# A change to a kernel

A Trainium2 kernel in raw Bass. Each change is traced through the code before it is run; then its result is given, and at the end why.

## The inputs

From the reference program:

~~~python
D_MODEL = 1024
BATCH = 1
SEQ = 256
DEPTH = 2
ROPE_THETA = 500000.0
NORM_EPS = 1e-6
QBLOCK = 128
N_BRANCH = 3
MLA_HEADS = 8
MLA_NOPE = 64
MLA_ROPE = 32
MLA_V = 64
MLA_Q_RANK = 384
MLA_KV_RANK = 256
HEAD_DIM = 64
PARTIAL_ROT_DIM = HEAD_DIM // 4
DIL_CONFIGS = ((128, 1), (512, 4), (2048, 16))
DIL_GROUPS = len(DIL_CONFIGS)
DIL_HEADS = 6
DIFF_HEADS = 4
D_FF = 2816
CONV_WIDTH = 3
GATE_COLS = N_BRANCH * D_MODEL
MLA_COLS = MLA_Q_RANK + MLA_KV_RANK + MLA_ROPE
DIL_COLS = DIL_GROUPS * 3 * DIL_HEADS * HEAD_DIM
DIFF_COLS = 3 * DIFF_HEADS * 2 * HEAD_DIM
IN_COLS = GATE_COLS + MLA_COLS + DIL_COLS + DIFF_COLS
SPLITS = [GATE_COLS, GATE_COLS + MLA_COLS, GATE_COLS + MLA_COLS + DIL_COLS]
MLA_OUT = MLA_HEADS * MLA_V
DIL_OUT = DIL_HEADS * HEAD_DIM
DIFF_OUT = DIFF_HEADS * 2 * HEAD_DIM
kernel_name = 'hybrid_mla_dilated_diff_encoder'
_drawn_inputs = setup_inputs
def setup_inputs(seed: int = 0) -> dict:
    key = jax.random.key(seed)
    ks = jax.random.split(key, 24)
    f32 = jnp.float32
    def nrm(k, shape, scale):
        return jax.random.normal(k, shape, f32) * scale
    def gain(k, n):
        return 1.0 + 0.02 * jax.random.normal(k, (DEPTH, n), f32)
    x = jax.random.normal(ks[0], (BATCH, SEQ, D_MODEL), f32)
    positions = jnp.arange(SEQ, dtype=jnp.int32)[None, :] + jax.random.randint(ks[1], (BATCH, 1), 0, 1024, dtype=jnp.int32)
    return {
        'x': x,
        'positions': positions,
        'attn_pre_norm': gain(ks[2], D_MODEL),
        'w_in': nrm(ks[3], (DEPTH, D_MODEL, IN_COLS), D_MODEL ** -0.5),
        'mla_q_norm': gain(ks[4], MLA_Q_RANK),
        'mla_w_uq': nrm(ks[5], (DEPTH, MLA_Q_RANK, MLA_HEADS * (MLA_NOPE + MLA_ROPE)), MLA_Q_RANK ** -0.5),
        'mla_kv_norm': gain(ks[6], MLA_KV_RANK),
        'mla_w_ukv': nrm(ks[7], (DEPTH, MLA_KV_RANK, MLA_HEADS * (MLA_NOPE + MLA_V)), MLA_KV_RANK ** -0.5),
        'diff_lambda': nrm(ks[8], (DEPTH, 4, HEAD_DIM), 0.1),
        'diff_subln': gain(ks[9], 2 * HEAD_DIM),
        'w_branch_mla': nrm(ks[10], (DEPTH, MLA_OUT, D_MODEL), MLA_OUT ** -0.5),
        'w_branch_dil': nrm(ks[11], (DEPTH, DIL_OUT, D_MODEL), DIL_OUT ** -0.5),
        'w_branch_diff': nrm(ks[12], (DEPTH, DIFF_OUT, D_MODEL), DIFF_OUT ** -0.5),
        'w_out': nrm(ks[13], (DEPTH, D_MODEL, D_MODEL), D_MODEL ** -0.5),
        'attn_post_norm': gain(ks[14], D_MODEL),
        'ffn_pre_norm': gain(ks[15], D_MODEL),
        'w_up': nrm(ks[16], (DEPTH, D_MODEL, 2 * D_FF), D_MODEL ** -0.5),
        'ffn_conv': nrm(ks[17], (DEPTH, CONV_WIDTH, 2 * D_FF), CONV_WIDTH ** -0.5),
        'w_down': nrm(ks[18], (DEPTH, D_FF, D_MODEL), D_FF ** -0.5),
        'ffn_post_norm': gain(ks[19], D_MODEL),
    }
def setup_inputs(seed=0):
    import zlib
    import numpy as np
    out = dict(_drawn_inputs(seed))
    spreads = {}
    factors = {'mla_q_norm': 8.0,
     'mla_kv_norm': 8.0,
     'ffn_post_norm': 3.623,
     'diff_lambda': 3.863,
     'diff_subln': 8.0}
    for name, (base, spread) in spreads.items():
        noise = np.random.default_rng([zlib.crc32(name.encode()), seed]).standard_normal(out[name].shape)
        drawn = base * np.exp(spread * noise) if base else spread * noise
        out[name] = __import__('jax').numpy.asarray(drawn.astype(out[name].dtype))
    for name, factor in factors.items():
        out[name] = (out[name] * factor).astype(out[name].dtype)
    return out
~~~

## The kernel

This version passes the check below. Parts that the changes do not touch are left out, as marked.

~~~python
from contextlib import ExitStack
import math
import numpy as np
import concourse.bass as bass
from concourse import mybir
F32 = mybir.dt.float32
F32R = mybir.dt.float32r
BF16 = mybir.dt.bfloat16
I32 = mybir.dt.int32
ALU = mybir.AluOpType
ACT = mybir.ActivationFunctionType
AX = mybir.AxisListType
P = 128
D = 1024
SEQ = 256
DEPTH = 2
NT = SEQ // P
KD = D // P
# ... lines 19 to 25 left out
D_FF = 2816
# ... lines 27 to 29 left out
DIFF0 = DIL0 + DIL_G * 3 * DIL_H * HD
MLA_SCALE = float(QK_M) ** -0.5
SCALE = float(HD) ** -0.5
MASKED = -(2.0 ** 100)
NB = 4
# ... lines 35 to 46 stand in the diff
    for c in range(2):
        pieces += [("mla", c, k, 4, 336) for k in (0, 4)]
    pieces += [("diff", 0, k, 4, 512) for k in (0, 4)]
    pieces += [("diff", 1, 0, 4, 512), ("uq", 0, 0, 3, 384), ("diff", 1, 4, 4, 512), ("uq", 1, 0, 3, 384)]
    pieces += [("diff", 2, 0, 4, 512), ("ukv", 0, 0, 2, 512), ("diff", 2, 4, 4, 512), ("ukv", 1, 0, 2, 512)]
# ... lines 52 to 66 left out
PIECES = plan_pieces()
NPIECE = len(PIECES)
OUT0 = PIECES.index(("out", 0, 0, 4, 512))
UP0 = PIECES.index(("up", 0, 0, 8, 256))
# ... lines 71 to 74 left out
    kind, c, k0, nk, _ = PIECES[n]
    if kind in ("uq", "ukv") or (k0 + nk == 8 and ((kind == "diff" and c < 2) or (kind == "dil" and c % 3 < 2))):
# ... lines 77 to 153 left out
def plan_tiles():
    tiles, first = [], {}
    for n, (kind, c, k0, nk, cols) in enumerate(PIECES):
# ... lines 157 to 162 left out
        order = [(h, t) for t in range(NT) for h in range(halves)] if kind == "down" else [(h, t) for h in range(halves) for t in range(NT)]
# ... lines 164 to 178 left out
    kind, c = TILES[m][0:2]
# ... lines 180 to 183 left out
def emptied(n):
# ... lines 185 to 188 left out
    return who, sum(1 for m in DONE_ORDER[:DONE_ORDER.index(n) + 1] if (TILES[m][0] in BY_DVE) == (who == "dve"))
def emptied_by_dve(m):
    return sum(1 for x in DONE_ORDER[:DONE_ORDER.index(m) + 1] if TILES[x][0] in BY_DVE)
# ... lines 192 to 197 left out
SRING = 4
TURN_BANKS = {"attn": [(0, 2), (2, 2), (4, 2), (6, 2)], "merged": [(0, 2), (2, 2), (4, 2), (6, 2)],
              "latent": [(0, 2), (2, 2), (4, 1)]}
TURN_BEFORE = {"attn": 0, "latent": 8, "merged": 11, "ffn": 15}
TURN_STEP = {"attn": 2, "latent": 1, "merged": 1, "ffn": 1}
# ... lines 203 to 209 stand in the diff
    out, rest = [], 2 * math.pi
    for _ in range(3):
        e = math.floor(math.log2(rest))
        q = 2.0 ** (e - 7)
        c = math.floor(rest / q) * q
# ... lines 215 to 219 left out
def build_trunk(nc, a, out):
    with ExitStack() as ctx:
        def sb(name, shape, dt=F32, scope=ctx):
            return scope.enter_context(nc.sbuf_tensor(name, shape, dt))
        def sem(name):
            return ctx.enter_context(nc.semaphore(name))
        sb("pad_512", [P, 96])
        x = sb("x_rows", [P, NT, D])
        hT_hi = sb("hT_hi", [P, KD, SEQ], F32R)
        hT_lo = sb("hT_lo", [P, KD, SEQ], F32R)
# ... lines 230 to 233 left out
        ident = sb("ident", [P, P])
# ... lines 235 to 246 left out
        roots = sb("roots", [P, 6])
# ... lines 248 to 264 left out
        with ExitStack() as two:
# ... lines 266 to 272 left out
            xn = sb("x_normed", [P, NT, D], scope=two)
# ... lines 274 to 286 left out
            ang = sb("ang", [P, NT, 16], scope=five)
            turns = sb("turns", [P, NT, 16], scope=five)
            inv_freq = sb("inv_freq", [P, 16], scope=five)
        with ExitStack() as four:
            conv = sb("conv_out", [P, 2, 2, 512], scope=four)
# ... lines 292 to 297 stand in the diff
        bank = [ctx.enter_context(nc.psum_tensor(f"bank{i}", [P, 512], F32)) for i in range(8)]
        S_BANK, O_BANK = (bank[4], bank[5]), bank[7]
        def t_bank(n):
            return bank[6 + n % 2] if n < N_EARLY else bank[6]
        def dil_place(i):
# ... lines 303 to 316 left out
        raw_landed = [sem(f"raw_landed{i}") for i in range(RING)]
        hi_done, lo_done, piece_used = sem("hi_done"), sem("lo_done"), sem("piece_used")
        tile_full, tile_emptied_act, tile_emptied_dve = sem("tile_full"), sem("tile_emptied_act"), sem("tile_emptied_dve")
        roped = sem("roped")
        turn_full, turn_hi, turn_emptied = sem("turn_full"), sem("turn_hi"), sem("turn_emptied")
        t_full, t_emptied = sem("t_full"), sem("t_emptied")
        score_full, max_done, exp_done, probs_ready = sem("score_full"), sem("max_done"), sem("exp_done"), sem("probs_ready")
# ... lines 324 to 330 stand in the diff
        roots_ready = sem("roots_ready")
        merged_ready = sem("merged_ready")
        post_squares, x_ready = sem("post_squares"), sem("x_ready")
        conv_mid, conv_done = sem("conv_mid"), sem("conv_done")
        gelu_done, g_ready, g_hi_done, g_lo_done = sem("gelu_done"), sem("g_ready"), sem("g_hi_done"), sem("g_lo_done")
        gain_landed = sem("gain_landed")
        x_landed = sem("x_landed")
        positions_landed, parameters_landed, par_turned = sem("positions_landed"), sem("parameters_landed"), sem("par_turned")
        attn_gain_landed = sem("attn_gain_landed")
        lambda_landed = sem("lambda_landed")
        ident_ready, distance_ready, class_ready, masks_ready = sem("ident_ready"), sem("distance_ready"), sem("class_ready"), sem("masks_ready")
        angles, tables, lam_sums, lam_exps = sem("angles"), sem("tables"), sem("lam_sums"), sem("lam_exps")
        seeded = sem("seeded")
        par_ready, out_landed = sem("par_ready"), sem("out_landed")
        slot_claimed, key_claimed = sem("slot_claimed"), sem("key_claimed")
# ... lines 346 to 350 left out
        def weight_source(l, kind, c, k0, nk, cols):
            if kind in ("mla", "diff", "dil", "gate"):
                c0 = {"mla": MLA0 + 336 * c, "diff": DIFF0 + 512 * c, "dil": DIL0 + 384 * c, "gate": 512 * c}[kind]
                src = a["w_in"]
            elif kind == "uq":
                src, c0 = a["mla_w_uq"], 384 * c
            elif kind == "ukv":
                src, c0 = a["mla_w_ukv"], 512 * c
            elif kind in ("bmla", "bdil", "bdiff"):
                src, c0 = a["w_branch_" + kind[1:]], 0
            elif kind == "out":
                src, c0 = a["w_out"], 512 * c
            elif kind == "up":
                src, c0 = a["w_up"], (c % 2) * D_FF + 256 * (c // 2)
            else:
                src, c0, k0 = a["w_down"], 0, 2 * c
# ... lines 367 to 375 left out
        def own_order2(cols):
            return cols.rearrange("p (c j r) -> p c r j", c=2, r=4)
        def by_class2(cols):
            return cols.rearrange("p (c r j) -> p c r j", c=2, r=4)
        def class_rows(dram):
            view = dram[0].rearrange("(j r) d -> r j d", r=4)
            return [(slice(64 * (r % 2), 64 * (r % 2) + 64), r // 2, view[r]) for r in range(4)]
        def wait_tile(eng, l, m):
            if m in GROUP_END:
                eng.wait_ge(piece_used, l * NPIECE + (RING + GROUP_END[m] + 1))
# ... lines 386 to 392 stand in the diff
            return bank[((4, 5, 6, 7), (2, 3, 4, 5))[t][k // 2]][:, (k % 2) * P:(k % 2 + 1) * P]
        def store_rows(eng, r_odd):
            for t in range(NT):
                for h in range(2):
                    s = slice(h * 512, h * 512 + 512)
                    part, t_of, dst = class_rows(out)[2 * t + r_odd]
                    eng.wait_ge(x_ready, X_START + 8 * DEPTH - 4 + 2 * t + h + 1)
# ... lines 400 to 402 left out
        def _(sp):
# ... lines 404 to 406 left out
            for l in range(DEPTH):
                for n, piece in enumerate(PIECES):
                    if l or n >= RING:
                        sp.wait_ge(lo_done, l * NPIECE + (n + 1))
# ... lines 411 to 416 left out
                    sp.dma_start(cut(raw, n), weight_source(l, *piece)).then_inc(raw_landed[n % RING], 16)
# ... lines 418 to 420 left out
        def _(pool):
# ... lines 422 to 463 left out
            def root(l, key, squared, count, first):
# ... lines 465 to 471 left out
                nc.gpsimd.tensor_tensor(roots[:, j:j + 1], mean_squares[:, j:j + 1], minus_half[:], ALU.pow).then_inc(roots_ready, 1)
            for l in range(DEPTH):
# ... lines 474 to 476 left out
                nc.gpsimd.tensor_tensor(half_rstd, rstd_attn, half[:].broadcast_to([P, 2]), ALU.mult).then_inc(rstd_done, 1)
# ... lines 478 to 485 left out
                for n in DONE_ORDER:
                    kind, c, _, t = TILES[n]
                    if kind == "mla" and c == 1:
# ... lines 489 to 491 left out
                        if t == NT - 1:
                            pool.drain()
                            pool.wait_ge(latent_means, l + 1)
                            nc.gpsimd.tensor_tensor(inverse_roots[:, 0:4], mean_eps[:, 0:4], minus_half[:].broadcast_to([P, 4]), ALU.pow).then_inc(latent_roots, 1)
# ... lines 496 to 518 left out
        def _(act):
# ... lines 520 to 533 left out
            def split_hi(l, n):
                nk, cols = PIECES[n][3:5]
                act.wait_ge(raw_landed[n % RING], (l * (NPIECE // RING) + (n // RING + 1)) * 16)
                act.wait_ge(piece_used, l * NPIECE + (n + 1))
                nc.scalar.activation(w_hi[:, n % RING, 0:nk * cols], raw[:, n % RING, 0:nk * cols], ACT.Copy).then_inc(hi_done, 1)
            def empty_tile(l, n):
# ... lines 540 to 543 left out
                src = bank[n % NB]
# ... lines 545 to 569 left out
            def empty_t(l, key):
# ... lines 571 to 589 left out
                elif what == "tp":
# ... lines 591 to 593 left out
                    else:
                        pair, qt, part = dil_place(i)
# ... lines 596 to 600 left out
                    if 8 <= i < 16:
                        nc.scalar.activation(probsT[:, slot, 0:2, :].rearrange("p k (t q) -> p t k q", t=2),
                                             T_BANK[:].rearrange("p (t k q) -> p t k q", t=2, k=2), ACT.Copy).then_inc(t_emptied, 1)
                    else:
                        nc.scalar.activation(probsT[:, slot, :, qt * P:qt * P + P], T_BANK[:].rearrange("p (b q) -> p b q", b=4),
                                             ACT.Copy).then_inc(t_emptied, 1)
                else:
                    nc.scalar.activation(diff_o[:, i, :], T_BANK[:], ACT.Copy, scale=par_all[:, l, G_SUB:G_SUB + 1]).then_inc(t_emptied, 1)
                    act.wait_ge(t_emptied, BASE + l * NTB + (n + 1))
                    nc.scalar.activation(diff_oT[:, 0, :, i * P:i * P + P], diff_o[:, i, :].rearrange("p (h q) -> p h q", h=4),
                                         ACT.Copy).then_inc(diff_hi, 1)
            def empty_turn(l, what):
# ... lines 613 to 616 left out
                for b, (k0, nk) in enumerate(TURN_BANKS[what]):
# ... lines 618 to 622 left out
                    act.wait_ge(turn_full, l * NTURN + m)
                    src = bank[4 + b]
# ... lines 625 to 633 left out
            def ffn_hi(l, t, pairs):
                for pair in pairs:
                    act.wait_ge(turn_full, l * NTURN + (TURN_BEFORE["ffn"] + FFN_FULL.index((t, pair)) + 1))
                    for k in (2 * pair, 2 * pair + 1):
                        last = nc.scalar.activation(tile_tokens(hT_hi[:, k, :], t), turned_bank(t, k).rearrange("p (h j) -> p j h", h=2), ACT.Copy,
                                                    scale=par_all[:, l, PRE_F + k:PRE_F + k + 1])
                    last.then_inc(turn_hi, 1)
            def begin_hi(l, t, pairs):
                for pair in pairs:
                    act.wait_ge(turn_full, l * NTURN + (4 * t + pair + 1))
                    for k in (2 * pair, 2 * pair + 1):
# ... lines 645 to 650 stand in the diff
                for t in range(NT):
                    last = nc.scalar.activation(xn[:, t, :], x[:, t, :], ACT.Square, scale=1.0 / 32, accum_out=ss[:, 2 * t:2 * t + 1])
                last.then_inc(squares, 1)
            def post_square(l, which, t, h):
                wait_tile(act, l, post_tile(which, t, h))
                nc.scalar.activation(xn[:, t, h * 512:h * 512 + 512], bank[post_tile(which, t, h) % NB][:], ACT.Square, scale=1.0 / 32,
                                     accum_out=ss[:, 4 + 2 * t + h:5 + 2 * t + h]).then_inc(post_squares, 1)
            def pre_square(l, t):
                for h in range(2):
                    act.wait_ge(x_ready, l * 8 + (X_START + 2 * t + h + 1))
                    last = nc.scalar.activation(xn[:, t, h * 512:h * 512 + 512], x[:, t, h * 512:h * 512 + 512], ACT.Square, scale=1.0 / 32,
                                                accum_out=ss[:, 2 * t + h:2 * t + h + 1])
                    last.then_inc(ffn_squares, 1)
            for l in range(DEPTH):
                for step in STEPS:
                    what = step[0]
                    if what == "pre":
                        if l:
                            split_hi(l, 2)
# ... lines 670 to 674 left out
                        if l == 0:
                            lambda_exps()
                    elif what == "turn" and (l == 0 or step[1] != "attn"):
                        empty_turn(l, step[1])
                    elif what == "mid":
# ... lines 680 to 691 stand in the diff
                            split_hi(l + 1, 1)
                        for t in range(NT):
                            for h in range(2):
                                post_square(l, 1, t, h)
                        if l + 1 < DEPTH:
                            begin_hi(l + 1, 0, range(4))
                            begin_hi(l + 1, 1, range(4))
                    elif what == "latent":
                        for t in range(NT):
                            act.wait_ge(tile_emptied_act, l * N_ACT + 4)
                            nc.scalar.activation(xn[:, t, 0:Q_RANK], mla_seq[:, t, 0:Q_RANK], ACT.Square,
                                                 accum_out=ss[:, 2 * t:2 * t + 1])
                            nc.scalar.activation(xn[:, t, 512:512 + KV_RANK], mla_seq[:, t, Q_RANK:Q_RANK + KV_RANK], ACT.Square,
# ... lines 705 to 725 left out
                    elif what == "pv":
                        g = step[1]
                        if g < 4 or g >= 8:
                            act.wait_ge(o_full, l * NPV + (g + 1))
                            if g < 4:
                                nc.scalar.activation(mla_oT[:, g, 0, :], O_BANK[:, 0:SEQ], ACT.Copy).then_inc(o_hi, 1)
                            else:
                                nc.scalar.activation(dil_oT[:, g - 8, 0, :], O_BANK[:, 0:SEQ], ACT.Copy).then_inc(o_hi, 1)
                    elif what == "w":
                        n = step[1]
                        kind, c, k0, nk, cols = PIECES[n]
                        if n + 2 < NPIECE and n != UP0 - 1 and (l == 0 or n):
                            split_hi(l, n + 2)
                        if kind == "out" and c == 0 and k0 == 4:
                            for t in range(NT):
# ... lines 741 to 762 stand in the diff
                                empty_tile(l, m)
            store_rows(act, 1)
        @block.vector
        def _(dve):
            V = nc.vector
            V.sem_inc(lo_done, RING)
            for started in (tile_emptied_dve, conv_done, o_emptied):
                V.sem_inc(started, BASE)
            V.sem_inc(x_ready, X_START)
# ... lines 772 to 776 left out
            V.tensor_copy(par_all[:, :, PRE_A:PRE_A + 8], bank[0][:, 0:16].rearrange("p (l c) -> p l c", l=DEPTH)).then_inc(par_ready, 1)
            dve.drain()
            def rope_angles():
# ... lines 780 to 803 left out
                V.tensor_scalar(turns[:], turns[:], math.pi / 2, None, ALU.add).then_inc(angles, 1)
            def other_classes():
# ... lines 806 to 810 left out
                V.tensor_scalar(other_class, other_class, 0.0, MASKED, ALU.is_gt, ALU.mult).then_inc(class_ready, 1)
# ... lines 812 to 818 left out
            def lambda_sums():
# ... lines 820 to 822 left out
                V.tensor_reduce(lam_sum[:], lam_prod[:], AX.X, ALU.add).then_inc(lam_sums, 1)
# ... lines 824 to 829 left out
            def split_lo(l, n):
                nk, cols = PIECES[n][3:5]
                s = slice(0, nk * cols)
                dve.wait_ge(hi_done, l * NPIECE + (n + 1))
                V.tensor_tensor(w_lo[:, n % RING, s], raw[:, n % RING, s], w_hi[:, n % RING, s].bitcast(F32), ALU.subtract).then_inc(lo_done, 1)
            def empty_turn(l, what):
                for b, (k0, nk) in enumerate(TURN_BANKS[what]):
# ... lines 837 to 841 left out
                    dve.wait_ge(turn_hi, l * NTURN + m)
                    src = bank[4 + b]
                    if what == "merged":
                        last = V.scalar_tensor_tensor(out=hT_lo[:, k0:k0 + 2, :], in0=src[:].rearrange("p (k q) -> p k q", k=2), scalar=0.5,
                                                      in1=hT_hi[:, k0:k0 + 2, :].bitcast(F32), op0=ALU.mult, op1=ALU.subtract)
                    else:
                        hi, lo = (latT_hi, latT_lo) if what == "latent" else (hT_hi, hT_lo)
                        g0 = {"attn": PRE_A, "latent": G_Q}[what]
                        for k in range(nk):
                            last = V.scalar_tensor_tensor(out=lo[:, k0 + k, :], in0=src[:, k * SEQ:(k + 1) * SEQ],
                                                          scalar=par_all[:, l, g0 + k0 + k:g0 + k0 + k + 1],
                                                          in1=hi[:, k0 + k, :].bitcast(F32), op0=ALU.mult, op1=ALU.subtract)
                    last.then_inc(turn_emptied, TURN_STEP[what])
            def ffn_lo(l, t, pair):
                dve.wait_ge(turn_hi, l * NTURN + (TURN_BEFORE["ffn"] + FFN_HI.index((t, pair)) + 1))
                for k in (2 * pair, 2 * pair + 1):
                    last = V.scalar_tensor_tensor(out=tile_tokens(hT_lo[:, k, :], t), in0=turned_bank(t, k).rearrange("p (h j) -> p j h", h=2),
# ... lines 859 to 870 stand in the diff
                    for k in (2 * pair, 2 * pair + 1):
                        cols = slice(t * P, (t + 1) * P)
                        last = V.scalar_tensor_tensor(out=hT_lo[:, k, cols], in0=begun_bank(t, k), scalar=par_all[:, l, PRE_A + k:PRE_A + k + 1],
                                                      in1=hT_hi[:, k, cols].bitcast(F32), op0=ALU.mult, op1=ALU.subtract)
                    last.then_inc(turn_emptied, 1)
            def negmax_of(l, p):
# ... lines 877 to 881 left out
                for i in (2 * p, 2 * p + 1):
# ... lines 883 to 887 left out
                    else:
                        qt = dil_place(i)[1]
                        V.tensor_tensor_reduce(out=probs[:, b, :], in0=S_BANK[b][:], in1=mask[:, qt, :], scale=-1.0, scalar=3.0e38,
                                               op0=ALU.add, op1=ALU.min, accum_out=negmax[:, 2 * b:2 * b + 1]).then_inc(max_done, 1)
# ... lines 892 to 915 left out
            def empty_o(l, g):
                if g < 4:
                    dve.wait_ge(o_hi, l * 7 + (g + 1))
                    V.tensor_tensor(mla_oT[:, g, 1, :], O_BANK[:, 0:SEQ], mla_oT[:, g, 0, :].bitcast(F32), ALU.subtract).then_inc(o_emptied, 1)
# ... lines 920 to 923 left out
                else:
                    pair = g - 8
                    dve.wait_ge(o_hi, l * 7 + (5 + pair))
                    V.tensor_tensor(dil_oT[:, pair, 1, :], O_BANK[:, 0:SEQ], dil_oT[:, pair, 0, :].bitcast(F32), ALU.subtract).then_inc(o_emptied, 1)
# ... lines 928 to 935 left out
                if g == 7:
                    dve.drain()
                    V.tensor_scalar(mean_eps[:, 0:8], ss[:, 0:8], 1.0 / P, EPS, ALU.mult, ALU.add).then_inc(head_means, 1)
            def normalise_heads(l):
                dve.wait_ge(head_roots, l + 1)
                for t in range(NT):
                    rows = diff_o[:, t, :].rearrange("p (h d) -> p h d", h=4)
                    V.tensor_tensor(rows, rows, inverse_roots[:, 4 * t:4 * t + 4].rearrange("p (h o) -> p h o", o=1).broadcast_to([P, 4, P]),
                                    ALU.mult).then_inc(diff_rows, 1)
            def pre_attn(l):
                dve.wait_ge(squares, l + 1)
                V.tensor_scalar(mean_eps[:, 0:2], ss[:, 0:4:2], EPS, None, ALU.add).then_inc(attn_means, 1)
            def post_gained(l, which, t, h):
# ... lines 949 to 951 left out
                V.tensor_tensor(post_scratch(which, t)[:, s], bank[m % NB][:], post_gain[:, s], ALU.mult).then_inc(tile_emptied_dve, 1)
            def post_scratch(which, t):
                return square_ffn[:] if which else merged[:, t, :]
            def post_add(l, which, t):
# ... lines 956 to 958 left out
                for h in range(2):
                    s = slice(h * 512, h * 512 + 512)
                    V.scalar_tensor_tensor(out=x[:, t, s], in0=post_scratch(which, t)[:, s], scalar=roots[:, j:j + 1], in1=x[:, t, s],
                                           op0=ALU.mult, op1=ALU.add).then_inc(x_ready, 1)
            def empty_branch(l, n):
                kind = PIECES[n][0]
                f = first_of(n)
                for m in range(f, f + 4):
# ... lines 967 to 970 left out
                    if kind == "bmla":
                        V.scalar_tensor_tensor(out=merged[:, t, s], in0=gates[:, t, g0:g0 + 512], scalar=1.0, in1=bank[m % NB][:],
                                               op0=ALU.add, op1=ALU.mult).then_inc(tile_emptied_dve, 1)
                    else:
                        gs = gates[:, t, g0:g0 + 512]
                        V.scalar_tensor_tensor(out=gs, in0=gs, scalar=1.0, in1=bank[m % NB][:],
                                               op0=ALU.add, op1=ALU.mult).then_inc(tile_emptied_dve, 1)
# ... lines 978 to 981 left out
            for l in range(DEPTH):
                for step in STEPS:
# ... lines 984 to 997 left out
                        empty_turn(l, step[1])
                        if step[1] == "merged":
                            split_lo(l, OUT0 + 1)
                    elif what == "mid":
# ... lines 1002 to 1014 stand in the diff
                            split_lo(l + 1, 1)
                        for t in range(NT):
                            dve.drain()
                            if t == 0:
# ... lines 1019 to 1046 left out
                    elif what == "td":
                        t = step[1]
                        dve.wait_ge(diff_hi, l * 2 + (t + 1))
                        V.tensor_tensor(diff_oT[:, 1, :, t * P:t * P + P], diff_o[:, t, :].rearrange("p (h q) -> p h q", h=4),
                                        diff_oT[:, 0, :, t * P:t * P + P].bitcast(F32), ALU.subtract).then_inc(diff_lo, 1)
                    elif what == "w":
                        n = step[1]
                        kind, c, k0, nk, cols = PIECES[n]
                        if n + 2 < NPIECE and n not in (OUT0 - 1, UP0 - 1) and (l == 0 or n):
                            split_lo(l, n + 2)
                        if kind in ("bmla", "bdiff", "bdil") and k0 + nk == K_TOTAL[kind]:
                            empty_branch(l, n)
                        elif kind == "out" and c == 0 and k0 == 4:
                            dve.wait_ge(gain_landed, (l * 2 + 1) * 16)
                            for t in range(NT):
# ... lines 1062 to 1072 stand in the diff
                            for j in range(2):
                                ch = 22 * b + 2 * u + j
                                o = j * SEQ
# ... lines 1076 to 1088 stand in the diff
            pe.sem_inc(piece_used, RING)
            pe.wait_ge(ident_ready, 1)
            def keep_clock(steps, into):
                for _ in range(steps):
                    PE.transpose(into, ident[:], ident[:])
            keep_clock(WARM_UP, bank[7][:, 0:P])
            pe.wait_ge(attn_gain_landed, 16)
            for l in range(DEPTH):
                last = PE.transpose(bank[0][:, 8 * l:8 * l + 8], par_rows[0:8, 3 * DEPTH + l, :], ident[0:8, 0:8])
            last.then_inc(par_turned, 1)
            keep_clock(WARM_UP_LOAD, bank[7][:, 0:P])
# ... lines 1100 to 1107 left out
            def passes(dst, lhs, rhs_hi, rhs_lo, start, stop):
                PE.matmul(dst, lhs[1], rhs_hi, start=start, stop=False)
                PE.matmul(dst, lhs[0], rhs_lo, start=False, stop=False)
                return PE.matmul(dst, lhs[0], rhs_hi, start=False, stop=stop)
# ... lines 1112 to 1128 left out
            def wait_turned(l, kind, c, k):
# ... lines 1130 to 1133 left out
                pe.wait_ge(turn_emptied, l * NTURN + (TURN_BEFORE[what] + TURN_STEP[what] * (kk // 2 + 1)))
            def use_first(n):
                hi, lo = cut(w_hi, n), cut(w_lo, n)
                k0, cols = PIECES[n][2], PIECES[n][4]
                left = [(k0 + k, t) for k in range(4) for t in range(NT)]
                if n == 0:
# ... lines 1140 to 1145 left out
                    pe.wait_ge(lo_done, 1 + RING)
# ... lines 1147 to 1149 left out
                else:
                    pe.wait_ge(lo_done, n + 1 + RING)
# ... lines 1152 to 1156 left out
                last.then_inc(piece_used, 1)
            def use_piece(l, n):
# ... lines 1159 to 1162 left out
                kind, c, k0, nk, cols = PIECES[n]
                if n in JOINED:
                    return
                parts = [n - 1, n] if n - 1 in JOINED else [n]
                hi, lo = cut(w_hi, n), cut(w_lo, n)
                pe.wait_ge(lo_done, l * NPIECE + (n + 1 + RING))
# ... lines 1169 to 1183 stand in the diff
                width = cols // halves
                if kind == "down":
                    f = NTILE - 4
                    pe.wait_ge(g_lo_done, l * NU + (c + 1))
                    start, stop = c == 0, c == NU - 1
                else:
                    f = first_of(n)
                    start, stop = PIECES[parts[0]][2] == 0, k0 + nk == K_TOTAL[kind]
                if kind == "bmla" or kind == "bdil":
                    pe.wait_ge(o_emptied, BASE + l * NPV + (4 if kind == "bmla" else NPV))
                if kind == "bdiff":
                    pe.wait_ge(diff_lo, l * 2 + 2)
                for m in range(f, f + NT * halves):
                    h, t = TILES[m][2:4]
                    if start:
                        if m >= NB:
# ... lines 1200 to 1202 left out
                            else:
                                pe.wait_ge(tile_emptied_dve, BASE + l * N_DVE + count)
                        else:
                            pe.wait_ge(tile_emptied_dve, BASE + l * N_DVE + 0)
                    for part in parts:
                        hi, lo = cut(w_hi, part), cut(w_lo, part)
# ... lines 1209 to 1216 left out
                        if m == f + NT * halves - 1:
                            last.then_inc(piece_used, 1)
                    if stop and m not in GROUP_END:
                        last.then_inc(tile_full, 1)
            def begin(l):
                pe.wait_ge(conv_done, BASE + l * 2 * NU)
                def turn_x(t):
                    for k in range(KD):
                        if k % 4 == 0:
                            pe.wait_ge(x_ready, l * 8 + (2 * t + k // 4 + 1))
                        if t == 1 and k in (4, 6):
                            pe.wait_ge(turn_emptied, l * NTURN + (k // 2 - 2 + 1))
# ... lines 1229 to 1231 left out
                def part(n, t):
                    hi, lo = cut(w_hi, n), cut(w_lo, n)
                    k0, cols = PIECES[n][2], PIECES[n][4]
                    pe.wait_ge(lo_done, l * NPIECE + (n + 1 + RING))
                    if n == 0:
                        pe.wait_ge(tile_emptied_dve, BASE + l * N_DVE - 3 + t)
                    for k in range(4):
                        if k % 2 == 0:
                            pe.wait_ge(turn_emptied, l * NTURN + (4 * t + (k0 + k) // 2 + 1))
# ... lines 1241 to 1246 left out
                part(0, 1).then_inc(piece_used, 1)
                part(1, 1).then_inc(piece_used, 1)
            def turn(l, what):
                before = TURN_BEFORE[what]
                if what == "attn":
                    pe.wait_ge(conv_done, BASE + l * 2 * NU)
                else:
                    pe.wait_ge(turn_emptied, l * NTURN + before)
# ... lines 1255 to 1257 left out
                if what == "merged":
                    pe.wait_ge(o_emptied, BASE + l * NPV + NPV)
                    pe.wait_ge(t_emptied, BASE + l * NTB + NTB)
                banks = TURN_BANKS[what]
                if what == "merged" or (what == "attn" and l == 0):
                    order = [(b, t) for b in range(len(banks)) for t in range(NT)]
                else:
                    order = [(b, t) for t in range(NT) for b in range(len(banks))]
                for b, t in order:
# ... lines 1267 to 1270 left out
                    if b % 2 == 0:
                        if what == "attn":
                            pe.wait_ge(x_landed, 16 * 4)
                            pe.wait_ge(x_ready, l * 8 + (2 * t + h + 1))
# ... lines 1275 to 1277 left out
                    for k in range(nk):
                        last = PE.transpose(bank[4 + b][:, k * SEQ + t * P:k * SEQ + t * P + P],
                                            rows[:, t, (k0 + k) * P:(k0 + k + 1) * P], ident[:])
                    if t == NT - 1:
                        last.then_inc(turn_full, TURN_STEP[what])
                if what in WAITS and (l or what != "attn"):
                    keep_clock(WAITS[what][NT], bank[3][:, 0:P])
            def turn_ffn(l, t):
# ... lines 1286 to 1295 stand in the diff
                n = T_OF[key]
                pe.wait_ge(t_emptied, BASE + l * NTB + (max(n - 1, 0) if n < N_EARLY else n))
                if key == ("tq", 0):
                    pe.wait_ge(turn_emptied, l * NTURN + TURN_BEFORE["merged"])
                return t_bank(n)
            def wait_heads(l, i):
# ... lines 1302 to 1308 left out
                pe.wait_ge(t_emptied, BASE + l * NTB + (last + 1))
            def scores(l, p):
# ... lines 1311 to 1332 left out
                else:
                    pair, qt = dil_place(2 * p)[0:2]
# ... lines 1335 to 1343 left out
            def products(l, g):
                last_turned = 2 * g + 1 if g < 8 else 16 + 4 * (g - 8) + 3
                pe.wait_ge(t_emptied, BASE + l * NTB + (T_OF[("tp", last_turned)] + 1))
                if g == 0:
                    pe.wait_ge(turn_emptied, l * NTURN + TURN_BEFORE["merged"])
                pe.wait_ge(o_emptied, BASE + l * NPV + g)
# ... lines 1350 to 1362 left out
                else:
                    pair = g - 8
# ... lines 1365 to 1427 left out
    kind, c = PIECES[n][0:2]
# ... lines 1429 to 1449 left out
~~~

## The check

Each version is built for the chip and then run in the instruction-level simulator with its race detector on. The run must end, and the outputs must be finite and agree with the reference within bounds. A version can fail by a data race, a semaphore race, a deadlock, NaN or inf, wrong values, a read of memory that it has not written, or a refusal by the build. The simulator fills memory that was never written with NaN and refuses most reads of bytes that still belong to an earlier tile. The race detector takes semaphore waits and drains, with what follows from them, as order. Queue order serves between TensorE's matmuls and transposes, except in the row-tile case below; on another engine it does not order a compute instruction's write after an earlier compute instruction's read, whatever the distance. It also counts as data races, when nothing orders them, two engines on one PSUM bank and 32-partition quadrant, reads included; two matmuls from different row tiles of one tiling mode into one bank and quadrant; and two Pool instructions in which different Q7 cores both read or both write the same 16 partitions, the cores being counted from each operand's start partition. A wait on an engine's compute instruction covers its earlier compute instructions. Most reads of SBUF or PSUM bytes last written under another tensor's name are refused, padding included.

## Change 1, to the kernel above

~~~diff
--- before.py
+++ after.py
@@ -35,12 +35,12 @@
 X_START = 4
 BASE = 1
 WAITS = {"attn": (4, 14, 22)}
-MID_WAIT = 24
+MID_WAIT = 14
 WARM_UP = 12
 WARM_UP_LOAD = 14
 RING = 3
 LAG = 2
-G_RING = 3
+G_RING = 2
 NU = D_FF // 256
 def plan_pieces():
     pieces = []
@@ -203,7 +203,7 @@
 NTURN = 23
 FFN_FULL = [(t, pair) for t in range(NT) for pair in range(4)]
 FFN_HI = FFN_FULL
-FFN_LO = [(0, 0), (0, 1), (1, 0), (1, 1), (0, 2), (1, 2), (0, 3), (1, 3)]
+FFN_LO = [(t, pair) for pair in range(4) for t in range(NT)]
 NPAR = 3 * FT * 2 + 22 + 1
 PRE_A, PRE_F, G_Q, G_KV, G_SUB, LAM = 132, 140, 148, 151, 153, 154
 def pieces_2pi():
@@ -292,6 +292,7 @@
             g_hi = sb("g_hi", [P, G_RING, 512], F32R, scope=four)
             g_lo = sb("g_lo", [P, G_RING, 512], F32R, scope=four)
             square_ffn = sb("square_ffn", [P, D], scope=four)
+            up_scaled = sb("up_scaled", [P, 2, 2, SEQ], scope=four)
         with ExitStack() as six:
             sb("pad_six", [P, 5120], scope=six)
             par_rows = sb("par_rows", [44, 4 * DEPTH, P], scope=six)
@@ -324,7 +325,8 @@
         o_full, o_hi, o_emptied = sem("o_full"), sem("o_hi"), sem("o_emptied")
         diff_rows, diff_hi, diff_lo = sem("diff_rows"), sem("diff_hi"), sem("diff_lo")
         squares, rstd_done = sem("squares"), sem("rstd_done")
-        ffn_squares, xn_done = sem("ffn_squares"), sem("xn_done")
+        ffn_squares = sem("ffn_squares")
+        root_rows_ready, scales_full, up_scaled_done = sem("root_rows_ready"), sem("scales_full"), sem("up_scaled_done")
         lat_squares, lat_normed = sem("lat_squares"), sem("lat_normed")
         attn_means, latent_means, latent_roots = sem("attn_means"), sem("latent_means"), sem("latent_roots")
         head_means, head_roots = sem("head_means"), sem("head_roots")
@@ -386,7 +388,13 @@
             else:
                 eng.wait_ge(tile_full, l * NFULL + full_count(m))
         def turned_bank(t, k):
-            return bank[((0, 1, 6, 7), (2, 3, 0, 1))[t][k // 2]][:, (k % 2) * P:(k % 2 + 1) * P]
+            return bank[((0, 1, 6, 7), (2, 3, 5, 0))[t][k // 2]][:, (k % 2) * P:(k % 2 + 1) * P]
+        def up_half(c, j):
+            if c == 0:
+                return bank[(4, 2)[j]][:, 0:SEQ]
+            return bank[4 + c % 4][:, j * SEQ:(j + 1) * SEQ]
+        root_rows = xn[:, 0, 0:NT * P].rearrange("p (t q) -> p t q", t=NT)
+        token_scale = xn[:, 0, 512:512 + SEQ]
         def tile_tokens(cols, t):
             return cols.rearrange("p (j r) -> p j r", r=4)[:, :, 2 * t:2 * t + 2]
         def begun_bank(t, k):
@@ -645,6 +653,11 @@
                         last = nc.scalar.activation(hT_hi[:, k, t * P:(t + 1) * P], begun_bank(t, k), ACT.Copy,
                                                     scale=par_all[:, l, PRE_A + k:PRE_A + k + 1])
                     last.then_inc(turn_hi, 1)
+            def gated_hi(l, u):
+                act.wait_ge(g_ready, l * NU + (u + 1))
+                if u >= G_RING:
+                    act.wait_ge(piece_used, l * NPIECE + (RING + PIECES.index(("down", u - G_RING, 0, 2, 1024)) + 1))
+                nc.scalar.activation(by_class2(g_hi[:, u % G_RING, :]), own_order2(conv[:, u % 2, 1, :]), ACT.Copy).then_inc(g_hi_done, 1)
             def pre_attn(l):
                 act.wait_ge(x_landed, 16 * 4)
                 act.wait_ge(x_ready, X_START + l * 8)
@@ -680,12 +693,11 @@
                         post_square(l, 0, 0, 1)
                         pre_square(l, 0)
                         post_square(l, 0, 1, 1)
-                        ffn_hi(l, 0, (0, 1))
+                        ffn_hi(l, 0, range(4))
+                        ffn_hi(l, 1, range(4))
+                        split_hi(l, UP0 + 1)
                         pre_square(l, 1)
-                        ffn_hi(l, 0, (2, 3))
-                        ffn_hi(l, 1, range(4))
                         act.dma_start(post_gain[:], a["ffn_post_norm"][l, :].partition_broadcast(P)).then_inc(gain_landed, 16)
-                        split_hi(l, UP0 + 1)
                     elif what == "end":
                         if l + 1 < DEPTH:
                             split_hi(l + 1, 0)
@@ -741,22 +753,21 @@
                                 post_square(l, 0, t, 0)
                         if kind == "up":
                             u, b = c // 2, c % 2
-                            act.wait_ge(piece_used, l * NPIECE + (RING + n + 1))
-                            if u >= 2:
+                            act.wait_ge(up_scaled_done, l * 2 * NU + (c + 1))
+                            if b == 1 and u >= 2:
                                 act.wait_ge(g_lo_done, l * NU + (u - 1))
                             for j in range(2):
                                 ch = 22 * b + 2 * u + j
-                                last = nc.scalar.activation(conv[:, u % 2, b, j * SEQ:(j + 1) * SEQ],
-                                                            bank[4 + c % 4][:, j * SEQ:(j + 1) * SEQ], ACT.Copy,
+                                last = nc.scalar.activation(conv[:, u % 2, b, j * SEQ:(j + 1) * SEQ], up_scaled[:, c % 2, j, :], ACT.Copy,
                                                             scale=par_all[:, l, 44 + ch:45 + ch])
                             last.then_inc(conv_mid, 1)
-                            if c % 2 == 1:
+                            if b == 1:
                                 act.wait_ge(conv_done, BASE + l * 2 * NU + c)
                                 nc.scalar.activation(conv[:, u % 2, 0, :], conv[:, u % 2, 0, :], ACT.Gelu_apprx_tanh).then_inc(gelu_done, 1)
-                                act.wait_ge(g_ready, l * NU + (u + 1))
-                                if u >= G_RING:
-                                    act.wait_ge(piece_used, l * NPIECE + (RING + PIECES.index(("down", u - G_RING, 0, 2, 1024)) + 1))
-                                nc.scalar.activation(by_class2(g_hi[:, u % G_RING, :]), own_order2(conv[:, u % 2, 1, :]), ACT.Copy).then_inc(g_hi_done, 1)
+                                if u:
+                                    gated_hi(l, u - 1)
+                        elif kind == "down" and c == NU - 1 - LAG:
+                            gated_hi(l, NU - 1)
                         elif kind != "down" and k0 + nk == K_TOTAL[kind] and kind not in BY_DVE:
                             f = first_of(n)
                             for m in range(f, f + tiles_of(n)):
@@ -859,12 +870,32 @@
                                                   scalar=par_all[:, l, PRE_F + k:PRE_F + k + 1],
                                                   in1=tile_tokens(hT_hi[:, k, :], t).bitcast(F32), op0=ALU.mult, op1=ALU.subtract)
                 last.then_inc(turn_emptied, 1)
-            def pre_scale(l, t):
+            def root_row(l, t):
                 j = ROOT["pre", t]
                 dve.wait_ge(roots_ready, l * 6 + (j + 1))
-                for h in range(2):
-                    s = slice(h * 512, h * 512 + 512)
-                    V.tensor_scalar(xn[:, t, s], x[:, t, s], roots[:, j:j + 1], None, ALU.mult).then_inc(xn_done, 1)
+                V.tensor_scalar(root_rows[:, t, :], ident[:], 0.0, roots[:, j:j + 1], ALU.mult, ALU.add).then_inc(root_rows_ready, 1)
+            def scale_rows(l):
+                dve.wait_ge(scales_full, l + 1)
+                for t in range(NT):
+                    V.tensor_copy(tile_tokens(token_scale, t), bank[3][:, t * P:(t + 1) * P].rearrange("p (h j) -> p j h", h=2))
+                dve.drain()
+            def scale_up(l, n, c):
+                dve.wait_ge(piece_used, l * NPIECE + (RING + n + 1))
+                if c == 0:
+                    scale_rows(l)
+                    for j in range(2):
+                        last = V.tensor_tensor(up_scaled[:, c % 2, j, :], up_half(c, j), token_scale, ALU.mult)
+                else:
+                    last = V.tensor_tensor(up_scaled[:, c % 2, :, :], bank[4 + c % 4][:].rearrange("p (j q) -> p j q", j=2),
+                                           token_scale.rearrange("p (o q) -> p o q", o=1).broadcast_to([P, 2, SEQ]), ALU.mult)
+                last.then_inc(up_scaled_done, 1)
+            def gated(l, u):
+                dve.wait_ge(gelu_done, l * NU + (u + 1))
+                V.tensor_tensor(conv[:, u % 2, 1, :], conv[:, u % 2, 1, :], conv[:, u % 2, 0, :], ALU.mult).then_inc(g_ready, 1)
+            def gated_lo(l, u):
+                dve.wait_ge(g_hi_done, l * NU + (u + 1))
+                V.tensor_tensor(by_class2(g_lo[:, u % G_RING, :]), own_order2(conv[:, u % 2, 1, :]),
+                                by_class2(g_hi[:, u % G_RING, :].bitcast(F32)), ALU.subtract).then_inc(g_lo_done, 1)
             def begin_lo(l, t, pairs):
                 for pair in pairs:
                     dve.wait_ge(turn_hi, l * NTURN + (4 * t + pair + 1))
@@ -1002,13 +1033,11 @@
                         for t in range(NT):
                             post_gained(l, 0, t, 1)
                             post_add(l, 0, t)
-                            if t == 1:
-                                ffn_lo(l, 0, 0)
-                                ffn_lo(l, 0, 1)
-                            pre_scale(l, t)
-                        for t, pair in FFN_LO[2:]:
+                        for t, pair in FFN_LO:
                             ffn_lo(l, t, pair)
+                        root_row(l, 0)
                         split_lo(l, UP0 + 1)
+                        root_row(l, 1)
                     elif what == "end":
                         if l + 1 < DEPTH:
                             split_lo(l + 1, 0)
@@ -1062,11 +1091,17 @@
                                 post_gained(l, 0, t, 0)
                         elif kind == "up":
                             u, b = c // 2, c % 2
+                            scale_up(l, n, c)
+                            if b == 0 and u >= 2:
+                                gated_lo(l, u - 2)
+                            if b == 1 and u >= 1:
+                                gated(l, u - 1)
                             dve.wait_ge(conv_mid, l * 2 * NU + (c + 1))
+                            dve.drain()
+                            cv, src = conv[:, u % 2, b, :], up_scaled[:, c % 2, :, :].rearrange("p j q -> p (j q)")
                             for j in range(2):
                                 ch = 22 * b + 2 * u + j
                                 o = j * SEQ
-                                cv, src = conv[:, u % 2, b, :], bank[4 + c % 4]
                                 V.scalar_tensor_tensor(out=cv[:, o + 1:o + SEQ], in0=src[:, o:o + SEQ - 1], scalar=par_all[:, l, ch:ch + 1],
                                                        in1=cv[:, o + 1:o + SEQ], op0=ALU.mult, op1=ALU.add)
                             dve.drain()
@@ -1076,13 +1111,12 @@
                                 last = V.scalar_tensor_tensor(out=cv[:, o:o + SEQ - 1], in0=src[:, o + 1:o + SEQ], scalar=par_all[:, l, 88 + ch:89 + ch],
                                                               in1=cv[:, o:o + SEQ - 1], op0=ALU.mult, op1=ALU.add)
                             last.then_inc(conv_done, 1)
-                            if c % 2 == 1:
-                                dve.drain()
-                                dve.wait_ge(gelu_done, l * NU + (u + 1))
-                                V.tensor_tensor(conv[:, u % 2, 1, :], conv[:, u % 2, 1, :], conv[:, u % 2, 0, :], ALU.mult).then_inc(g_ready, 1)
-                                dve.wait_ge(g_hi_done, l * NU + (u + 1))
-                                V.tensor_tensor(by_class2(g_lo[:, u % G_RING, :]), own_order2(conv[:, u % 2, 1, :]),
-                                                by_class2(g_hi[:, u % G_RING, :].bitcast(F32)), ALU.subtract).then_inc(g_lo_done, 1)
+                        elif kind == "down" and c == NU - 1 - LAG:
+                            gated_lo(l, NU - 2)
+                            dve.drain()
+                            gated(l, NU - 1)
+                            dve.drain()
+                            gated_lo(l, NU - 1)
         @block.tensor
         def _(pe):
             PE = nc.tensor
@@ -1169,15 +1203,21 @@
                 if kind == "up":
                     u, b = c // 2, c % 2
                     if c >= 4:
-                        pe.wait_ge(conv_done, BASE + l * 2 * NU + (c - 3))
-                    for j in range(2):
-                        for k in range(8):
-                            if c == 0 and j == 0 and k % 2 == 0:
-                                last_of = max(FFN_LO.index((t, k // 2)) for t in range(NT))
-                                pe.wait_ge(turn_emptied, l * NTURN + (TURN_BEFORE["ffn"] + last_of + 1))
-                            last = passes(bank[4 + c % 4][:, j * SEQ:(j + 1) * SEQ],
-                                          (hi[:, k, j * P:(j + 1) * P], lo[:, k, j * P:(j + 1) * P]),
-                                          hT_hi[:, k, :], hT_lo[:, k, :], k == 0, k == 7)
+                        pe.wait_ge(up_scaled_done, l * 2 * NU + (c - 3))
+                    order = [(k, j) for k in range(8) for j in range(2)] if c == 0 else [(k, j) for j in range(2) for k in range(8)]
+                    for k, j in order:
+                        if c == 0 and j == 0 and k % 2 == 0:
+                            last_of = max(FFN_LO.index((t, k // 2)) for t in range(NT))
+                            pe.wait_ge(turn_emptied, l * NTURN + (TURN_BEFORE["ffn"] + last_of + 1))
+                        last = passes(up_half(c, j), (hi[:, k, j * P:(j + 1) * P], lo[:, k, j * P:(j + 1) * P]),
+                                      hT_hi[:, k, :], hT_lo[:, k, :], k == 0, k == 7)
+                    if c == 0:
+                        last.then_inc(piece_used, 1)
+                        pe.wait_ge(root_rows_ready, l * NT + NT)
+                        for t in range(NT):
+                            last = PE.matmul(bank[3][:, t * P:(t + 1) * P], root_rows[:, t, :], ident[:], start=True, stop=True)
+                        last.then_inc(scales_full, 1)
+                        return
                     last.then_inc(piece_used, 1)
                     return
                 halves = 2 if cols == 1024 else 1
@@ -1286,10 +1326,10 @@
                 pe.wait_ge(tile_emptied_dve, BASE + l * N_DVE + emptied_by_dve(post_tile(0, 1, t)))
                 for k in range(KD):
                     if k % 4 == 0:
-                        pe.wait_ge(xn_done, l * 4 + (2 * t + k // 4 + 1))
-                    if t == 1 and k in (4, 6):
-                        pe.wait_ge(turn_emptied, l * NTURN + (TURN_BEFORE["ffn"] + FFN_LO.index((0, k // 2 - 2)) + 1))
-                    last = PE.transpose(turned_bank(t, k), xn[:, t, k * P:(k + 1) * P], ident[:])
+                        pe.wait_ge(x_ready, l * 8 + (X_START + 2 * t + k // 4 + 1))
+                    if t == 1 and k == 6:
+                        pe.wait_ge(turn_emptied, l * NTURN + (TURN_BEFORE["ffn"] + FFN_LO.index((0, 0)) + 1))
+                    last = PE.transpose(turned_bank(t, k), x[:, t, k * P:(k + 1) * P], ident[:])
                     if k % 2 == 1:
                         last.then_inc(turn_full, 1)
             def wait_t(l, key):
~~~

### Trace

1. Inventory.
- Constants: `MID_WAIT` 24→14, `G_RING` 3→2, and `FFN_LO` becomes pair-major.
- `up_scaled` [P,2,2,256] is added after `square_ffn`.
- `xn_done` goes; `root_rows_ready`, `scales_full` and `up_scaled_done` come.
- `turned_bank` for t=1 becomes banks 2,3,5,0. `up_half` puts c=0 in banks 4 and 2. `root_rows` and `token_scale` are views of `xn[:,0]`.
- ACT: `gated_hi` is deferred by one u, "mid" is reordered, and conv centre taps read `up_scaled`.
- DVE: `pre_scale` gives way to `root_row`, `scale_rows` and `scale_up`; `gated` and `gated_lo` are deferred.
- PE: c=0 runs k-major over two banks, then two matmuls into bank 3; `turn_ffn` transposes `x`.

2. Space. Scope `four` before: conv 8192 + 6144 + 6144 + 4096 = 24576 B. After: 8192 + 4096 + 4096 + 4096 + 4096 = 24576 B. The total is unchanged. Offsets move: `square_ffn` is now at 16384 and `up_scaled` at 20480. Scopes are opened one after another, so `xn` of scope `two` may share addresses with `four`. Now `token_scale` must live through all up pieces, so an overlap with conv, g or `up_scaled` would be fatal. Lines 266-272, which place `xn`, are left out; nothing printed shows an overlap.

3. Mathematics. `root_rows[p,q] = ident*0 + roots[p]`. The Trainium skill's TensorE page gives a matmul as lhsT.T @ rhs, so bank 3 holds out[m,n] = sum over p of roots[p]*ident[p,n] = roots[n], on every partition. `scale_rows` maps "(h j) -> j h" into `tile_tokens`, exactly as `ffn_hi` maps the transposed rows, so token order agrees. Per-token scaling commutes with the up matmul, and it comes before the conv mixes tokens. The centre tap and both side taps all read `up_scaled`. Values hold.

4. Mid, waits. `x_ready` gets 2 per `post_add`; PE wants `l*8 + X_START + 2*t + k//4 + 1`, so for l=0 that is 5,6 then 7,8, the same values `pre_square` uses. PE t=1, k=4 writes bank 5, which ACT and DVE last read in the merged turn, whose `turn_emptied` PE consumed during the out matmuls. At k=6 it writes bank 0, held by (0,0), and waits for index 0 plus 1. Does this cycle? DVE `ffn_lo(0,0)` needs `turn_hi` 1, ACT gives it after PE's t=0, and DVE has finished both `post_add` by then. `FFN_LO` entry (1,0) needs `turn_hi` index 4+1, from PE's t=1 pair 0, which precedes k=6. ACT's pair (1,3) needs only the first emptying. No cycle.

5. Roots. ACT's `pre_square(l,1)` now follows all `ffn_hi` and `split_hi(UP0+1)`. DVE does `root_row(0)`, `split_lo(UP0+1)`, `root_row(1)`; each needs ACT work that precedes and does not wait on it. `post_add` for t=1 needs its root, and if the Pool takes pre 0 first, that needs only `x_ready` of t=0. Pool lines 496-518 are left out, but ACT's order of `pre_square(l,0)` before `post_square(l,0,1,1)` is kept.

6. Are `root_rows` bytes overwritten by ACT scratch? `pre_square(l,0)` writes `xn[:,0]`; `root_row` waits `roots_ready`, which follows it through Pool. Later mid writes, `post_square(l,0,1,1)` and `pre_square(l,1)`, go to `xn[:,1]`. The next ACT write to `xn[:,0]` is at "end", after ACT waited for `up_scaled_done` of c=21, so `token_scale` is finished with. That closes the scratch question.

7. Up c=0. At k=0 PE waits index of (1,0)+1 = 2, so bank 2 (t=1 pair 0) has been read by ACT and DVE; k=2,4,6 wait 4,6,8. Bank 4 and bank 2 each hold one open group, so the PSUM page's warning about `first_mm` clearing another group's bits does not bite. Bank 3 comes after wait 8, so its old pair is gone; its second `start=True` clears bits only, and nothing accumulates. `piece_used` is raised before the `root_rows_ready` wait; DVE then waits `scales_full`, `l+1`. PE meanwhile writes banks 5, 6, 7, while DVE reads 3, 4, 2. Down 0 in banks 0-3 waits `g_lo_done`, long after those reads.

8. Operands. `scale_up` has one PSUM and one SBUF input, a broadcast on the SBUF side; `scale_rows` ends with `dve.drain()` before `token_scale` is read. `tensor_scalar` mixes an immediate and a [P,1] scalar, both allowed.

9. `up_scaled` slot c%2. Writer at c, readers at c-2: ACT (waited as `conv_mid`) and the DVE taps. DVE write after own read needs more than queue order: step c-1 runs `dve.drain()` after its `conv_mid` wait, before step c. For c=2 that drain is in step 1. PE's bank reuse at c=4 waits `up_scaled_done` 1, at c=21 waits 18: the reader of c-4 in both cases.

10. Conv slots. ACT writes b=0 of u=2 after `up_scaled_done` 5; DVE ran `gated(0)`, the reader of that half, at c=3, before it. For b=1, u=2, ACT waits `g_lo_done` 1, from `gated_lo(0)` at c=4, which itself waited `g_hi_done` 1, covering ACT's own read. `gated(u-1)` at c=2u+1 follows the drain of step 2u, so side taps are visible. Gelu waits `conv_done` for c-1, then DVE waits `gelu_done`.

11. G ring of 2. By `LAG`, down u would follow up 2u+5. At up 7 ACT runs `gated_hi(2)` and waits for down 0; down 0 needs `g_lo_done` 1, given at c=4. At up 21 `gated_hi(9)` waits for down 7, needing `gated_lo(7)` at c=18. The tail at down 8: DVE `gated_lo(8)` ran at c=20, so down 8 can run; then `gated_lo(9)`, drain, `gated(10)`; ACT `gated_hi(10)` waits `g_ready` 11 and down 8; DVE drain, then `gated_lo(10)`. `split_hi`/`split_lo` of down 10 precede these calls and need only up 21 used. Every g_lo write is covered by `g_hi_done`, whose ACT write waited for the slot's down. Counts reach 11 each; no starvation.

12. `keep_clock` for `MID_WAIT` has its target bank left out; a target of bank 5 after t=1 would collide with `ffn_hi`, but nothing printed says so. Likewise no printed line still uses `xn_done`.

13. Weighing. No printed line fails. The riskiest new access is `token_scale` in `xn[:,0]`, live across the whole FFN; ACT's `up_scaled_done` wait closes it against scratch writes, and its address against scope `four` rests on unseen lines. A pass is forecast.

Verdict before the run: it passes the check (chance of passing: 83 in 100).

### Result

The version passed the check. It also gave the right result on a Trainium2 chip.

## Why change 1 passed

A near version failed with a data race:

~~~text
RaceCondition: Single-core race (core 0)
READ(conv_out) without proper synchronization with prior op WRITE(conv_out) which is DVE instruction #471, but this READ is only synchronized with DVE instructions through #470.
Prior Instruction I-3620 : DVE TensorScalarPtr out=[dt.float32@conv_out_set+512:[[2048, 128], [1, 255]]] in=[dt.float32@up_scaled_set+513:[[1024, 128], [1, 255]], dt.float32@par_all_set+130:[[310, 128], [1, 1]], dt.float32@conv_out_set+512:[[2048, 128], [1, 255]]] op0=AluOpType.mult reverse0=False op1=AluOpType.add reverse1=False apply_transpose=False is_tensor_scalar_addr=False is_scalar_tensor_tensor=True is_tensor_tensor_scan=False negate_second_output=False 
[cut]
~~~

From that version to this one:

~~~diff
--- before.py
+++ after.py
@@ -1114,4 +1114,5 @@
                         elif kind == "down" and c == NU - 1 - LAG:
                             gated_lo(l, NU - 2)
+                            dve.drain()
                             gated(l, NU - 1)
                             dve.drain()
~~~

The tail under `elif kind == "down" and c == NU - 1 - LAG` is the easiest place to break. `gated(l, NU - 1)` reads `conv[:, 0, 1, :]`, which the last up piece's side taps (c=21, u=10) wrote on the same engine.

In the loop, `gated(l, u - 1)` runs two pieces after those taps, behind later drains. No up piece follows c=21. The wait on `gelu_done` does not help: ACT waits `conv_done` only for `BASE + l * 2 * NU + c`, 21 finished pieces, so c=21's own taps are not covered.

The near version differs only by the `dve.drain()` after `gated_lo(l, NU - 2)`. Its message names write #471, `conv_out_set+512` with 255 elements, source `up_scaled_set+513` and scalar `par_all_set+130`. That is the right tap for u%2=0, b=1, j=0, slot 1, ch=42 (88+42=130). Sync "through #470" likely comes from the drain between the taps. The reader is cut from the message, but only `gated(l, NU - 1)` fits: `gated_lo(l, NU - 2)` reads the other half of `conv`, and later readers of these bytes stand behind the drain or `g_ready`.

The deciding rule comes from the check and its message: DVE queue order does not make a read after a write safe. The Trainium skill's VectorE page likewise denies that the automatic flush does. With `gated_lo` between, the near version's effect on a chip is not shown.

The trace in hindsight. The forecast was right. 

Step 10 came nearest: its "follows the drain of step 2u" is right for u-1 from 0 to 9, but `gated(10)` has no such step. Step 11 lists "`gated_lo(9)`, drain, `gated(10)`" yet tests only slot reuse, counts and starvation, never that drain, so the real risk was passed unnamed. The final step ranked `token_scale` highest instead.

Steps 2, 5, 11 and 12 rested partly on left-out lines: where `xn` is placed, the order of the Pool's roots, the piece order under `LAG`, and `keep_clock`'s target. The pass settles these for the simulator; the chip run gave the right result.

To carry over. When work is deferred by one trip of a software-pipelined loop, check the tail copy separately: where the next trip supplied a drain between a VectorE write and its VectorE read, the tail needs a drain written out there or a wait that covers that write, and a wait on another engine counts for that write only up to the increment that engine itself waited for.
